# A change to a kernel

A Trainium2 kernel in raw Bass. Each change is traced through the code before it is run; then its result is given, and at the end why.

## The inputs

From the reference program:

~~~python
D_MODEL = 1024
BATCH = 1
SEQ = 512
DEPTH = 2
GRID_W = 64
CTX_LEN = 256
HEAD_DIM = 64
A_HEADS = 8
A_KV_HEADS = 2
B_HEADS = 8
WIN_R = 8
WIN_C = 16
C_HEADS = 4
C_DK = 128
C_DV = 128
CONV_K = 5
CHUNK = 64
Q_BLOCK = 128
D_FF = 4 * D_MODEL
N_BRANCH = 3
ROPE_BASE = 10000.0
EPS = 1e-6
A_Q = A_HEADS * HEAD_DIM
A_KV = A_KV_HEADS * HEAD_DIM
B_W = B_HEADS * HEAD_DIM
C_K = C_HEADS * C_DK
C_V = C_HEADS * C_DV
BRANCH_W = A_Q
IN_SPLITS = (A_Q, A_KV, A_KV, B_W, B_W, B_W, 2 * C_K + C_V, C_V, 2 * C_HEADS, 2 * C_HEADS, N_BRANCH * D_MODEL)
IN_OFFSETS = [int(o) for o in np.cumsum(IN_SPLITS)[:-1]]
N_IN = sum(IN_SPLITS)
F32 = jnp.float32
kernel_name = 'hybrid_dit_gqa_natten_gdelta'
_drawn_inputs = setup_inputs
def setup_inputs(seed: int = 0) -> dict:
    key = jax.random.key(seed)
    ks = jax.random.split(key, 24)
    def nrm(k, shape, scale):
        return scale * jax.random.normal(k, shape, F32)
    def gain(k, shape):
        return 1.0 + 0.02 * jax.random.normal(k, shape, F32)
    dt = jnp.exp(jax.random.uniform(ks[10], (DEPTH, 2, C_HEADS), F32, math.log(1e-3), math.log(1e-1)))
    return {
        'x': nrm(ks[0], (BATCH, SEQ, D_MODEL), 1.0),
        'c': nrm(ks[1], (BATCH, D_MODEL), 1.0),
        'ctx': nrm(ks[2], (BATCH, CTX_LEN, D_MODEL), 1.0),
        'c_ctx': nrm(ks[3], (D_MODEL,), 1.0),
        'w_mod': nrm(ks[4], (DEPTH, D_MODEL, 6 * D_MODEL), 0.5 * D_MODEL ** -0.5),
        'b_mod': nrm(ks[5], (DEPTH, 6 * D_MODEL), 0.01),
        'norm_mix': gain(ks[6], (DEPTH, D_MODEL)),
        'w_in': nrm(ks[7], (DEPTH, D_MODEL, N_IN), D_MODEL ** -0.5),
        'q_norm_a': gain(ks[8], (DEPTH, HEAD_DIM)),
        'k_norm_a': gain(ks[9], (DEPTH, HEAD_DIM)),
        'rpb_b': nrm(ks[11], (DEPTH, B_HEADS, 2 * WIN_R - 1, 2 * WIN_C - 1), 0.1),
        'conv_c': nrm(ks[12], (DEPTH, CONV_K, 2 * C_K + C_V), CONV_K ** -0.5),
        'a_log_c': jnp.log(jax.random.uniform(ks[13], (DEPTH, 2, C_HEADS), F32, 1.0, 16.0)),
        'dt_bias_c': dt + jnp.log(-jnp.expm1(-dt)),
        'o_norm_c': gain(ks[14], (DEPTH, C_DV)),
        'w_branch': nrm(ks[15], (DEPTH, N_BRANCH, BRANCH_W, D_MODEL), BRANCH_W ** -0.5),
        'w_out': nrm(ks[16], (DEPTH, D_MODEL, D_MODEL), D_MODEL ** -0.5),
        'norm_ffn': gain(ks[17], (DEPTH, D_MODEL)),
        'w_ffn1': nrm(ks[18], (DEPTH, D_MODEL, D_FF), D_MODEL ** -0.5),
        'w_ffn2': nrm(ks[19], (DEPTH, D_FF, D_MODEL), D_FF ** -0.5),
        'norm_final': gain(ks[20], (D_MODEL,)),
    }
def setup_inputs(seed=0):
    import zlib
    import numpy as np
    out = dict(_drawn_inputs(seed))
    spreads = {}
    factors = {'b_mod': 2.698,
     'norm_mix': 8.0,
     'q_norm_a': 8.0,
     'k_norm_a': 8.0,
     'rpb_b': 23.861,
     'o_norm_c': 8.0,
     'norm_ffn': 4.414,
     'norm_final': 8.768}
    for name, (base, spread) in spreads.items():
        noise = np.random.default_rng([zlib.crc32(name.encode()), seed]).standard_normal(out[name].shape)
        drawn = base * np.exp(spread * noise) if base else spread * noise
        out[name] = jnp.asarray(drawn.astype(out[name].dtype))
    for name, factor in factors.items():
        out[name] = (out[name] * factor).astype(out[name].dtype)
    return out
~~~

## The kernel

This version passes the check below. Parts that the changes do not touch are left out, as marked.

~~~python
from contextlib import ExitStack
import numpy as np
import concourse.bass as bass
from concourse import mybir
F32 = mybir.dt.float32
F32R = mybir.dt.float32r
ALU = mybir.AluOpType
ACT = mybir.ActivationFunctionType
AX = mybir.AxisListType
P = 128
D = 1024
KC = D // P
LAT, CTX = 512, 256
TOK = LAT + CTX
TT, LT = TOK // P, LAT // P
# ... lines 16 to 53 left out
    pair = (i % HD) // 2
# ... lines 55 to 70 left out
    def mark(self, *key, by=1):
        self.n += by
        self.book[(self.name,) + key] = self.n
        return self.sem, by
    def at(self, *key):
        if self.book["final"]:
            return self.sem, self.book[(self.name,) + key]
        return self.sem, 1
def program(nc, a, out, x_store, skew, bias_rows, z_store, book):
    book["final"] = book.get("final", False)
    with ExitStack() as ctx:
# ... lines 82 to 98 left out
        eps = sb("eps", [P, 2])
# ... lines 100 to 127 left out
        qT, kT = r(0, 4, TOK), r(3072, 4, TOK)
# ... lines 129 to 136 left out
        craw = r(U0, 2, TOK + 8)
        cacc = r(U0 + 2048, 2, TOK + 8)
        csq, crr = r(U0 + 4096, 2, TOK), r(U0 + 6144, 2, TOK)
# ... lines 140 to 147 left out
        gex = sb("gex", [P, TT, 4, 8])
# ... lines 149 to 169 left out
        tiles = ([4, 5, 0, 1, 2, 3], [5, 4, 3, 2, 1, 0])
# ... lines 171 to 173 left out
        later_mods = [(0, cb) for cb in range(4, 12)] + [(1, cb) for cb in range(12)]
        mod_steps = {(4 * n // 3 // 5, 4 * n // 3 % 5): m for n, m in enumerate(later_mods)}
# ... lines 176 to 181 stand in the diff
            return v.unsqueeze(1).to_broadcast([P, C_H, HALF])
        def along(v, n=P):
# ... lines 184 to 196 left out
        act_done, dve_done, pool_done, pe_done = sig("act_done"), sig("dve_done"), sig("pool_done"), sig("pe_done")
# ... lines 198 to 213 left out
        def pair(*key):
            return PS[book.get(("ps",) + key, 0) % 4]
        def free(*key, by=2):
            return ps_free[book.get(("ps",) + key, 0) % 4], by
# ... lines 218 to 301 left out
        def weights(pe, l, name, i=0):
            pe.wait_ge(*pool_done.at("wlo", l, name, i))
            s = where[l, name, i][2] % NSPL
            return slot_view(wh, s, l, name, i), slot_view(wl, s, l, name, i)
# ... lines 306 to 308 left out
        def _(pe):
            turn["n"] = 0
            mm, tr = nc.tensor.matmul, nc.tensor.transpose
            def project(key, w, ntok, rhs=None, kn=KC, m0=0, ready=None, ps=None, done=True):
                (ah, al), (rh, rl) = w, rhs or (hh, hl)
                ps = take(pe, *key)
                for t0, t1 in ((0, LAT), (LAT, TOK))[:1 if ntok == LAT else 2]:
                    for k in range(kn):
                        if ready and t0 == 0:
                            pe.wait_ge(*ready(k))
                        ahk, alk = ah[:, k, m0:m0 + P], al[:, k, m0:m0 + P]
                        mm(ps[:, t0:t1], ahk, rh[:, k, t0:t1], start=(k == 0), stop=False)
                        mm(ps[:, t0:t1], ahk, rl[:, k, t0:t1], start=False, stop=False)
                        last = mm(ps[:, t0:t1], alk, rh[:, k, t0:t1], start=False, stop=(k == kn - 1))
                last.then_inc(*filled(*key))
# ... lines 324 to 435 left out
            def delta_decays(l, s, d):
                pe.wait_ge(*pool_done.at("R", l, s, d))
# ... lines 438 to 452 left out
            def delta_keys(l, s):
                key_products(take(pe, "G", l, s), kT, l, s).then_inc(*filled("G", l, s))
            def delta_queries(l, s):
                key_products(take(pe, "Q", l, s), qT, l, s).then_inc(*filled("Q", l, s))
# ... lines 457 to 462 left out
            def norm(l, which, ntok):
                ps = take(pe, "ss", l, which)
                for k in range(KC):
                    pe.wait_ge(*act_done.at("sq", l, which, k))
                    for t0, t1 in ((0, LAT), (LAT, TOK))[:1 if ntok == LAT else 2]:
                        last = mm(ps[:, t0:t1], ones, sq_n[:, k % 2, t0:t1], start=(k == 0), stop=(k == KC - 1))
# ... lines 469 to 472 left out
            for l in range(DEPTH):
# ... lines 474 to 492 left out
                else:
                    norm(l, "mix", TOK)
# ... lines 495 to 501 stand in the diff
                        gate_project(l, p - 12)
                    if p == 1:
                        project(("baT", l), weights(pe, l, "ba"), TOK)
                        slot_read(l, "ba", 0, "baT", l)
                    if p == 2:
                        pe.wait_ge(*read("baT", l))
                        ps = take(pe, "ba", l)
# ... lines 509 to 515 stand in the diff
                            b = 32 * t
                            mm(ps[:, b:b + 4], cst[:, C_UI:C_UI + P], gt[:, t, 0:4], start=True, stop=True)
                            mm(ps[:, b + 4:b + 8], cst[:, C_LI:C_LI + P], gt[:, t, 4:8], start=True, stop=True)
# ... lines 519 to 523 left out
                        last.then_inc(*filled("gc", l))
                    if p >= 3 and c_order[p - 3] < 8:
# ... lines 526 to 532 stand in the diff
                        turn_values(("ktok", l, p - 5), kT[:, p - 5, :], dve_done.at("l2", l, p - 1), ktok)
                    if 6 <= p < 10:
                        turn_values(("vtok", l, p - 6), vT4[:, p - 6, :], act_done.at("silu", l, p + 2), vtok)
                gate_project(l, 3)
                pe.wait_ge(*read("ktok", l, 3))
# ... lines 538 to 544 stand in the diff
                    for i in range(5):
                        for d in range(2):
# ... lines 547 to 566 left out
                    for d in range(2):
                        pe.wait_ge(*pool_done.at("kbe", l, s, d))
# ... lines 569 to 579 left out
                    for c in range(2):
# ... lines 581 to 586 left out
                        for d in range(2):
                            pe.wait_ge(*pool_done.at("vb", l, s, d))
# ... lines 589 to 601 left out
                        out_wanted = want_out(l, tiles[0][s])
                        o = [so[d][rows[d], 512:1024] for d in range(2)]
                        if out_wanted:
                            for d in range(2):
                                pe.wait_ge(*pool_done.at("qd", l, s, d))
                            for h in range(C_H):
# ... lines 608 to 615 stand in the diff
                        for h in range(C_H):
                            for d in range(2):
# ... lines 618 to 623 left out
                        if out_wanted:
                            for d in range(2):
                                pe.wait_ge(*pool_done.at("AQ", l, s, d))
# ... lines 627 to 632 left out
                for m in range(4):
                    project(("qk", l, m), weights(pe, l, "qa", m), TOK if l == 0 else LAT)
# ... lines 635 to 642 left out
                for m in range(2):
                    project(("qk", l, 4 + m), weights(pe, l, "ka", m), TOK)
                    slot_read(l, "ka", m, "qk", l, 4 + m)
                project(("vaT", l), weights(pe, l, "va"), TOK)
                slot_read(l, "va", 0, "vaT", l)
                turn_values(("va", l), vraw[:, 0, :], read("vaT", l), va)
                for j in range(6):
# ... lines 650 to 652 left out
                    for t0, t1 in ((0, LAT), (LAT, TOK))[:1 if n == LAT else 2]:
                        last = mm(ps[:, t0:t1], blk, asq[:, t0:t1], start=True, stop=True)
# ... lines 655 to 703 left out
        def attention_scalar(eng, l):
            work = att_pairs(l)
            for p in range(len(work) + 2):
                if p < len(work):
                    br, hp, t = work[p]
                    n = key_tiles(br, t) * P
                    for u in range(2):
# ... lines 711 to 716 left out
                        nc.scalar.activation(prob[br][p % 2][:, u, 0:n], score_ps(l, p)[u][:, 0:n], ACT.Exp,
                                             bias=stat[:, sl, 0:1], accum_out=stat[:, sl, 1:2])\
# ... lines 719 to 738 left out
        def _(sp):
# ... lines 740 to 743 left out
            for n, (l, name, i, kn, pieces, _) in enumerate(slots):
# ... lines 745 to 753 left out
                if n >= NRAW:
                    before = slots[n - NRAW][:3]
                    if slots[n - NRAW][5]:
                        sp.wait_ge(*pool_done.at("wlo", *before))
# ... lines 758 to 773 left out
        def _(act):
            A = nc.scalar.activation
            def norm(l, which, ntok):
                for k in range(KC):
# ... lines 778 to 784 left out
                    A(sq_n[:, k % 2, 0:ntok], xT[:, k, 0:ntok], ACT.Square).then_inc(*act_done.mark("sq", l, which, k))
                act.wait_ge(*full("ss", l, which))
                act.wait_ge(*dve_done.at("eps"))
# ... lines 788 to 793 left out
                for k in range(KC):
                    if which == "fin":
                        act.wait_ge(*pool_done.at("hx", l, which, k))
                        A(fin_T[:, k, 0:ntok], ht[:, k % 3, 0:ntok], ACT.Copy, scale=pcols[:, 0, k:k + 1])\
                            .then_inc(*act_done.mark("fin", k))
                    else:
                        act.wait_ge(*dve_done.at("aff", l, which, k))
                        A(hh[:, k, 0:ntok], ht[:, k % 3, 0:ntok], ACT.Copy).then_inc(*act_done.mark("hhi", l, which, k))
            sent = [0]
            def high(l, name, i=0, ahead=2, cap=None):
                last = where[l, name, i][2] + ahead
                last = min(last, len(order) - 1 if cap is None else where[cap][2])
                while sent[0] <= last:
# ... lines 807 to 812 left out
                    A(slot_view(wh, n % NSPL, *slot), w, ACT.Copy).then_inc(*act_done.mark("whi", *slot))
# ... lines 814 to 818 left out
            A(ccol[:, :, 0:2].rearrange("p k c -> p c k"), craw_c[:, :, :], ACT.Silu).then_inc(*act_done.mark("ccol"))
            for l in range(DEPTH):
                nt = TOK if l == 0 else LAT
                if l == 0:
                    for t in range(TT):
                        act.wait_ge(*full("x", t))
                        A(xT[:, :, t * P:t * P + P], pair("x", t)[:, :].rearrange("p (k n) -> p k n", k=KC), ACT.Copy)\
# ... lines 826 to 839 left out
                def silu_gate(l, m):
                    high(l, "z", m, cap=(l, "z", 3))
                    act.wait_ge(*full("z", l, m))
                    A(z_early[:, m, 0:nt], pair("z", l, m)[:, 0:nt], ACT.Silu).then_inc(*free("z", l, m))
                act.wait_ge(*dve_done.at("craw0", l))
                for p in range(15):
                    if p < 12:
                        j = c_order[p]
                        high(l, "c", j, cap=(l, "z", 3))
                        act.wait_ge(*full("c", l, j))
# ... lines 850 to 863 stand in the diff
                    if p == 2:
                        decays(l)
                    if 2 <= p < 14 and c_order[p - 2] < 8:
                        j = c_order[p - 2]
# ... lines 868 to 880 stand in the diff
                silu_gate(l, 3)
                for m in range(4):
# ... lines 883 to 886 left out
                A(gex[:, :, 2:4, :].rearrange("p t a b -> p t (a b)"), gcs[:, :, 16:32], ACT.Exp)\
                    .then_inc(*act_done.mark("gex2", l))
                act.wait_ge(*dve_done.at("gdiff", l))
                A(gex[:, :, 1, :], gtmp[:, :, :], ACT.Exp).then_inc(*act_done.mark("gex1", l))
                def delta_decays(l, s, d):
# ... lines 892 to 894 left out
                    A(flat(wbuf[d]), flat(wbuf[d]), ACT.Exp, scale=-1.0).then_inc(*act_done.mark("W", l, s, d))
# ... lines 896 to 898 left out
                def delta_queries(l, s):
                    if s == 0:
                        act.wait_ge(*z_saved.at(l))
                    act.wait_ge(*full("Q", l, s))
                    for d in range(2):
                        if s:
                            act.wait_ge(*full("so", l, 2 * s - 1, d))
                        A(flat(aqbuf[d]), pair("Q", l, s)[:, 512 * d:512 * d + 256], ACT.Copy)\
                            .then_inc(*free("Q", l, s, by=1))
                def delta_turned(l, s):
                    act.wait_ge(*full("AT", l, s))
                    for d in range(2):
                        A(flat(tbuf[d]), pair("AT", l, s)[:, 512 * d:512 * d + 256], ACT.Copy)\
                            .then_inc(*free("AT", l, s, by=1))
# ... lines 913 to 919 stand in the diff
                            act.wait_ge(*full("pw", l, s, d, i))
                            if i == 0:
                                act.wait_ge(*dve_done.at("A", l, s, d))
                            A(flat(power(d, i)[2]), pair("pw", l, s, d, i)[:, 0:256], ACT.Copy)\
                                .then_inc(*free("pw", l, s, d, i, by=1 if i < 4 else 2))
                    for d in range(2):
                        act.wait_ge(*full("kcd", l, s, d))
                        A(cdbuf[d].rearrange("p c h n -> p c (h n)"),
                          pair("kcd", l, s, d)[:, :].rearrange("p (c n) -> p c n", c=2)[:, :, 0:256], ACT.Copy, scale=-1.0)\
# ... lines 929 to 932 left out
                    for c in range(2):
                        for d in range(2):
                            n, lo = 2 * s + c, 64 * (c if d == 0 else 1 - c)
                            act.wait_ge(*full("vn", l, n))
                            A(flat(vnbuf[d])[lo:lo + 64, :], pair("vn", l, n)[lo:lo + 64, 512 * d:512 * d + 512], ACT.Copy)\
                                .then_inc(*free("vn", l, n, by=1))
                            if s == TT - 1 and 2 * c + d < 3:
# ... lines 940 to 946 stand in the diff
                    act.wait_ge(*full("qk", l, j))
                    A(qk[:, j, 0:n], pair("qk", l, j)[:, 0:n], ACT.Copy).then_inc(*free("qk", l, j))
                    if j == 1:
                        act.wait_ge(*dve_done.at("oss", l))
                        A(small[:, 0:24], small[:, 0:24], ACT.Sqrt, scale=1.0 / P, bias=eps[:, 0:1])\
# ... lines 952 to 954 left out
                A(vraw[:, 0, :], pair("vaT", l)[:, 0:TOK], ACT.Copy).then_inc(*free("vaT", l))
                act.wait_ge(*full("va", l))
                A(flat(va), pair("va", l)[:, 0:TOK], ACT.Copy).then_inc(*free("va", l))
                act.wait_ge(*read("va", l))
                for j in range(6):
# ... lines 960 to 962 left out
                    A(asq[:, 0:n], qk[:, j, 0:n], ACT.Square).then_inc(*act_done.mark("asq", l, j))
                    act.wait_ge(*full("ass", l, j))
                    A(arr[:, 0:n], pair("ass", l, j)[:, 0:n], ACT.Sqrt, scale=1.0 if j < 4 else 1.0 / HD,
                      bias=eps[:, 1:2] if j < 4 else eps[:, 0:1])\
                        .then_inc(*free("ass", l, j))
                    for x in (2 * j, 2 * j + 1):
# ... lines 969 to 971 left out
                        if x < 8:
                            act.wait_ge(*full(name, l, m))
                            dst, sc = (qB, kB)[x // 4][:, m, :], (SCALE, 1.0)[x // 4]
                            A(windowed(dst[:, 0:LAT]),
                              pair(name, l, m)[:, 0:LAT].rearrange("p (r g c) -> p r g c", r=8, g=8), ACT.Copy, scale=sc)\
                                .then_inc(*free(name, l, m, by=2 if n == LAT else 1))
                            if n == TOK:
                                A(dst[:, LAT:TOK], pair(name, l, m)[:, LAT:TOK], ACT.Copy, scale=sc)\
                                    .then_inc(*free(name, l, m, by=1))
                        else:
# ... lines 982 to 984 left out
                            A(windowed(vraw[:, m % 2, 0:LAT]),
                              pair("vbT", l, m)[:, 0:LAT].rearrange("p (r g c) -> p r g c", r=8, g=8), ACT.Copy)\
                                .then_inc(*free("vbT", l, m, by=1))
                            A(vraw[:, m % 2, LAT:TOK], pair("vbT", l, m)[:, LAT:TOK], ACT.Copy)\
                                .then_inc(*free("vbT", l, m, by=1))
                attention_scalar(act, l)
                def branch_high(l, n, k):
                    A(ohi[n][:, k, 0:nt], (oA, oB, oC)[n][:, k, 0:nt], ACT.Copy).then_inc(*act_done.mark("ohi", l, n, k))
# ... lines 993 to 1003 left out
                for k in range(KC):
                    act.wait_ge(*dve_done.at("merge", l, 23))
                    A(hh[:, k, 0:nt], mT[:, k, 0:nt], ACT.Copy).then_inc(*act_done.mark("mhi", l, k))
# ... lines 1007 to 1009 left out
                for j in range(FF // P):
# ... lines 1011 to 1019 left out
                    A(fh[:, j // GF % 2, j % GF, 0:nt], f, ACT.Copy).then_inc(*act_done.mark("fhi", l, j))
# ... lines 1021 to 1026 left out
            for t in range(LT):
                act.wait_ge(*full("fin", t))
                A(r(16384 + 1024 * t, 1024), pair("fin", t)[:, :], ACT.Copy).then_inc(*free("fin", t))
        @block.vector
        def _(dve):
            V = nc.vector
            def inverse_root(l, which, ntok):
                dve.wait_ge(*read("ss", l, which))
                V.reciprocal(rs_n[:, 0:ntok], rs_n[:, 0:ntok]).then_inc(*dve_done.mark("rs", l, which))
            def norm(l, which, ntok):
# ... lines 1037 to 1041 left out
                for k in range(KC + 1):
                    if k < KC:
                        dve.wait_ge(*pool_done.at("hx", l, which, k))
# ... lines 1045 to 1055 left out
            def attention(l):
                work = att_pairs(l)
                for p in range(len(work) + 2):
                    if p < len(work):
# ... lines 1060 to 1062 left out
                        for u in range(2):
                            ps, sl = score_ps(l, p)[u], 2 * (p % 4) + u
                            if br == "B" and t < LT:
                                h = 2 * hp + u
                                dve.wait_ge(*pool_done.at("E", l, h))
                                V.tensor_tensor(ps[:, 0:256], ps[:, 0:256], ebias[:, h % 4, (1, 0, 0, 2)[t], :], ALU.add)\
                                    .then_inc(*dve_done.mark("bias", l, p, u))
                                dve.wait_ge(*dve_done.at("bias", l, p, u))
                            V.tensor_reduce(stat[:, sl, 0:1], ps[:, 0:n], AX.X, ALU.max, negate=True)\
                                .then_inc(*dve_done.mark("max", l, p, u))
                    if 1 <= p <= len(work):
                        sums = stat[:, 2 * ((p - 1) % 4):2 * ((p - 1) % 4) + 2, 1:2]
                        dve.wait_ge(*act_done.at("exp", l, p - 1, 1))
                        V.reciprocal(sums, sums).then_inc(*dve_done.mark("rsum", l, p - 1))
                    if p >= 2:
# ... lines 1078 to 1084 left out
                        V.tensor_tensor(o, ps, inv, ALU.mult).then_inc(*dve_done.mark("o", l, p - 2))
# ... lines 1086 to 1110 left out
            def norm_gain(l, w):
                dve.wait_ge(*read("modT", l, 6 * w + 3))
                V.scalar_tensor_tensor(out=gains[:, l, w, :, :], in0=modcs[:, l, 24 * w + 8:24 * w + 16, :], scalar=1.0,
                                       in1=along(pcols[:, l, R_MIX + 8 * w:R_MIX + 8 * w + 8], 2),
                                       op0=ALU.add, op1=ALU.mult).then_inc(*dve_done.mark("gain", l, w))
            V.memset(eps[:, 0:1], EPS)
            V.memset(eps[:, 1:2], HD * EPS).then_inc(*dve_done.mark("eps"))
            V.memset(ccol[:, :, :], 0.0).then_inc(*dve_done.mark("ccol0"))
            for l in range(DEPTH):
                nt = TOK if l == 0 else LAT
                pcol, modc = pcols[:, l, :], modcs[:, l, :, :]
                if l == 0:
# ... lines 1123 to 1129 left out
                        modulation(0, cb)
                        modulation_columns(0, cb)
# ... lines 1132 to 1138 stand in the diff
                    V.tensor_tensor(gt[:, :, :], pair("ba", l)[:, 0:96].rearrange("p (t n) -> p t n", t=TT)[:, :, 8:16],
                                    abc[:, 1, :].unsqueeze(1).to_broadcast([P, TT, 8]), ALU.add)\
                        .then_inc(*free("ba", l, by=1))
                    dve.wait_ge(*read("ba", l))
                    V.scalar_tensor_tensor(out=gtmp[:, :, :], in0=gt[:, :, :], scalar=-1.0, in1=gt[:, :, :],
                                           op0=ALU.mult, op1=ALU.max).then_inc(*dve_done.mark("absa", l))
# ... lines 1145 to 1151 left out
                    V.scalar_tensor_tensor(out=gt[:, :, :], in0=gt[:, :, :], scalar=-1.0,
                                           in1=abc[:, 0, :].unsqueeze(1).to_broadcast([P, TT, 8]),
                                           op0=ALU.mult, op1=ALU.mult).then_inc(*dve_done.mark("g", l))
                    V.tensor_scalar(nbeta[:, :, :], bg[:, :, 0:8], -1.0, None, ALU.mult)\
# ... lines 1156 to 1158 left out
                V.memset(craw[:, :, :], 0.0).then_inc(*dve_done.mark("craw0", l))
                for p in range(15):
                    if p < 12:
                        j = c_order[p]
# ... lines 1163 to 1168 stand in the diff
                                ins = V.tensor_scalar(cacc[:, j % 2, 0:W], craw[:, j % 2, 0:W], tap, None, ALU.mult)
                            else:
                                dve.wait_ge(*dve_done.at("tap", l, j, q - 1))
                                ins = V.scalar_tensor_tensor(out=cacc[:, j % 2, 0:W], in0=craw[:, j % 2, q:q + W],
                                                             scalar=tap, in1=cacc[:, j % 2, 0:W], op0=ALU.mult, op1=ALU.add)
# ... lines 1174 to 1191 stand in the diff
                            dve.wait_ge(*full(name, l, m))
                            V.tensor_copy(dst[:, :, m * P:m * P + P],
# ... lines 1194 to 1199 left out
                V.tensor_tensor(gex[:, :, 0, :], gex[:, :, 0, :], bg[:, :, 0:8], ALU.mult)\
                    .then_inc(*dve_done.mark("gb", l))
                dve.wait_ge(*z_saved.at(l))
                V.memset(state[:, 0, :, :], 0.0).then_inc(*dve_done.mark("S0", l))
                seen = set()
# ... lines 1205 to 1211 stand in the diff
                def delta_keys(l, s, d):
                    dve.wait_ge(*act_done.at("W", l, s, d))
                    dve.wait_ge(*full("G", l, s))
                    V.tensor_tensor(flat(pbuf[d]), pair("G", l, s)[:, 512 * d:512 * d + 256], flat(wbuf[d]), ALU.mult)\
                        .then_inc(*free("G", l, s, by=1))
                    dve.wait_ge(*(read if d else read_first)("G", l, s))
                    dve.wait_ge(*pool_done.at("MB", l, s, d))
                    V.tensor_tensor(pbuf[d], pbuf[d], p2buf[d], ALU.mult).then_inc(*dve_done.mark("A", l, s, d))
# ... lines 1220 to 1227 left out
                for d in range(2):
                    delta_keys(l, 0, d)
                for s in range(TT):
# ... lines 1231 to 1251 left out
                    for c in range(2):
# ... lines 1253 to 1257 left out
                        for d in range(2):
                            dve.wait_ge(*(pe_done.at("S", l, n, d, 0) if out_wanted else full("so", l, n, d)))
                            dve.wait_ge(*pool_done.at("Sdec", l, n, d))
# ... lines 1261 to 1281 left out
                dve.wait_ge(*pool_done.at("osq", l))
# ... lines 1283 to 1285 left out
                V.reciprocal(small[:, 32:32 + 4 * to], small[:, 0:4 * to]).then_inc(*dve_done.mark("orr", l))
                dve.wait_ge(*dve_done.at("orr", l))
                ov = Otok[:, 0:to, :].rearrange("p t (h n) -> p (t h) n", h=C_H)
                V.tensor_tensor(ov, ov, along(small[:, 32:32 + 4 * to]), ALU.mult).then_inc(*dve_done.mark("onrm", l))
                for t in range(to):
# ... lines 1291 to 1293 left out
                    V.scalar_tensor_tensor(out=oC[:, :, t * P:t * P + P],
                                           in0=pair("oT", l, t)[:, 0:512].rearrange("p (h n) -> p h n", h=C_H),
                                           scalar=pcol[:, R_ONORM:R_ONORM + 1], in1=siluz[:, :, t * P:t * P + P],
                                           op0=ALU.mult, op1=ALU.mult).then_inc(*free("oT", l, t))
                for j in range(6):
                    n = TOK if j >= 4 else nt
                    dve.wait_ge(*read("ass", l, j))
                    V.reciprocal(arr[:, 0:n], arr[:, 0:n]).then_inc(*dve_done.mark("arr", l, j))
                    dve.wait_ge(*dve_done.at("arr", l, j))
                    g = pcol[:, (R_QN if j < 4 else R_KN):(R_QN if j < 4 else R_KN) + 1]
                    V.scalar_tensor_tensor(out=qk[:, j, 0:n], in0=qk[:, j, 0:n], scalar=g, in1=arr[:, 0:n],
                                           op0=ALU.mult, op1=ALU.mult).then_inc(*dve_done.mark("qkn", l, j))
# ... lines 1306 to 1308 left out
                    dve.wait_ge(*pool_done.at("cos", l, j))
# ... lines 1310 to 1328 left out
                for x in range(24):
# ... lines 1330 to 1333 left out
                    V.tensor_tensor(g if n else acc, pair("br", l, x)[:, 0:nt], g, ALU.mult).then_inc(*free("br", l, x))
# ... lines 1335 to 1345 left out
                def residual(key, j, gate):
                    dve.wait_ge(*full(*key))
                    sp_ = spans(nt)
                    for t0, t1, c in sp_:
                        V.scalar_tensor_tensor(out=xT[:, j, t0:t1], in0=pair(*key)[:, t0:t1],
                                               scalar=modc[:, gate + j, c:c + 1], in1=xT[:, j, t0:t1],
                                               op0=ALU.mult, op1=ALU.add).then_inc(*free(*key, by=2 // len(sp_)))
# ... lines 1353 to 1356 left out
                for g in range(NG + 1):
                    if g < NG:
                        for j in range(GF * g, GF * g + GF):
                            f = ftmp[:, j % 2, 0:nt]
                            dve.wait_ge(*read("ff1", l, j))
                            V.tensor_tensor(f, f, f, ALU.mult).then_inc(*dve_done.mark("fsq", l, j))
# ... lines 1363 to 1374 left out
        def _(pool):
# ... lines 1376 to 1401 left out
            def split(l, name, i=0):
# ... lines 1403 to 1405 left out
                G.tensor_tensor(slot_view(wl, n % NSPL, l, name, i), w,
                                slot_view(wh, n % NSPL, l, name, i).bitcast(F32), ALU.subtract)\
                    .then_inc(*pool_done.mark("wlo", l, name, i))
            def normed(l, which, ntok, ks=range(KC)):
                pool.wait_ge(*dve_done.at("rs", l, which))
                for k in ks:
                    if k >= 3:
                        pool.wait_ge(*(act_done.at("fin", k - 3) if which == "fin" else dve_done.at("h", l, which, k - 3)))
                    G.tensor_tensor(ht[:, k % 3, 0:ntok], xT[:, k, 0:ntok], rs_n[:, 0:ntok], ALU.mult)\
                        .then_inc(*pool_done.mark("hx", l, which, k))
            for l in range(DEPTH):
                load_params(l)
            for l in range(DEPTH):
# ... lines 1419 to 1431 left out
                pool.wait_ge(*pool_done.at("hx", l, "mix", KC - 1))
# ... lines 1433 to 1449 left out
                def delta_masks(l, s, d):
                    t = tiles[d][s]
# ... lines 1452 to 1457 left out
                    G.tensor_tensor(rbuf[d], over_heads(masks[m_cum[d]]), along(gt[:, t, 4 * d:4 * d + 4], HALF), ALU.mult)\
                        .then_inc(*pool_done.mark("R", l, s, d))
                def delta_betas(l, s, d):
                    t = tiles[d][s]
                    if s:
                        pool.wait_ge(*full("X", l, s - 1, d, 4))
                    G.tensor_tensor(p2buf[d], over_heads(masks[m_strict[d]]), along(nbeta[:, t, 4 * d:4 * d + 4], HALF),
                                    ALU.mult).then_inc(*pool_done.mark("MB", l, s, d))
                def delta_queries(l, s, d):
                    t = tiles[d][s]
                    pool.wait_ge(*read("bc", l, s, d))
                    G.tensor_tensor(qdbuf[s % 2][d], qT[:, :, t * P:t * P + P].rearrange("p h (c n) -> p c h n", c=2),
                                    qdbuf[s % 2][d], ALU.mult).then_inc(*pool_done.mark("qd", l, s, d))
                    pool.wait_ge(*read("Q", l, s))
                    pool.wait_ge(*act_done.at("W", l, s, d))
                    G.tensor_tensor(aqbuf[d], aqbuf[d], wbuf[d], ALU.mult).then_inc(*pool_done.mark("QW", l, s, d))
                    pool.wait_ge(*pool_done.at("QW", l, s, d))
                    G.tensor_tensor(aqbuf[d], aqbuf[d], over_heads(masks[m_aq[d]]), ALU.mult)\
                        .then_inc(*pool_done.mark("AQ", l, s, d))
                def delta_keys(l, s, d):
                    t = tiles[d][s]
                    if s == 0:
                        pool.wait_ge(*read("vtok", l, 3))
                        pool.wait_ge(*read("ktok", l, 3))
                        pool.wait_ge(*dve_done.at("gb", l))
                        pool.wait_ge(*z_saved.at(l))
                    if s:
                        pool.wait_ge(*full("so", l, 2 * s - 1, d))
                    G.tensor_tensor(kbuf[d], ktok[:, t, :].rearrange("p (h n) -> p h n", h=C_H),
                                    along(gex[:, t, 0, 4 * d:4 * d + 4]), ALU.mult)\
                        .then_inc(*pool_done.mark("kbe", l, s, d))
                    G.tensor_tensor(vbbuf[d], vtok[:, t, :].rearrange("p (h n) -> p h n", h=C_H),
                                    along(bg[:, t, 4 * d:4 * d + 4]), ALU.mult).then_inc(*pool_done.mark("vb", l, s, d))
                def state_decay(l, s, c):
                    for d in range(2):
                        t, cc, n = tiles[d][s], (c if d == 0 else 1 - c), 2 * s + c
                        if n:
                            pool.wait_ge(*full("so", l, n - 1, d))
                        pool.wait_ge(*(read_first("so", l, n - 1, d) if n else dve_done.at("S0", l)))
                        G.tensor_tensor(state[:, (n + 1) % 2, 4 * d:4 * d + 4, :], state[:, n % 2, 4 * d:4 * d + 4, :],
                                        along(gex[:, t, 2 + cc, 4 * d:4 * d + 4]), ALU.mult)\
                            .then_inc(*pool_done.mark("Sdec", l, n, d))
                for d in range(2):
                    delta_masks(l, 0, d)
# ... lines 1502 to 1509 stand in the diff
                        for d in range(2):
                            delta_masks(l, s + 1, d)
                    state_decay(l, s, 0)
                    for d in range(2):
                        t = tiles[d][s]
                        pool.wait_ge(*full("kcd", l, s, d))
                        pool.wait_ge(*act_done.at("gex1", l))
                        G.tensor_tensor(kbuf[d], ktok[:, t, :].rearrange("p (h n) -> p h n", h=C_H),
                                        along(gex[:, t, 1, 4 * d:4 * d + 4]), ALU.mult)\
                            .then_inc(*pool_done.mark("kd", l, s, d))
# ... lines 1520 to 1534 left out
                G.tensor_tensor(osq[:, 0:to, :], Otok[:, 0:to, :], Otok[:, 0:to, :], ALU.mult)\
                    .then_inc(*pool_done.mark("osq", l))
# ... lines 1537 to 1542 left out
                for j in range(6):
# ... lines 1544 to 1546 left out
                    G.tensor_tensor(rtmp[:, 1, :], qk[:, j, 0:LAT], cst[:, C_COS:C_COS + LAT], ALU.mult)\
                        .then_inc(*pool_done.mark("cos", l, j))
# ... lines 1549 to 1555 left out
                def bias_load(h):
                    if h >= 2:
                        pool.wait_ge(*pool_done.at("E", l, h - 2))
# ... lines 1559 to 1561 left out
                def bias(h):
                    pool.wait_ge(*e_in[h % 2].at(l, h))
                    if h >= 4:
                        pool.wait_ge(*dve_done.at("bias", l, na + per * (h // 2 - 2) + LT - 1, h % 2))
# ... lines 1566 to 1571 left out
                    ins.then_inc(*pool_done.mark("E", l, h))
                pool.wait_ge(*skewed.at("rows"))
                for p in range(len(work)):
                    br, hp, t = work[p]
                    if p == na - 1:
# ... lines 1577 to 1579 left out
                        G.memset(eraw[:, :, :, :], 0.0).then_inc(*pool_done.mark("eraw0", l))
                        pool.wait_ge(*pool_done.at("eraw0", l))
# ... lines 1582 to 1630 left out
~~~

## The check

Each version is built for the chip and then run in the instruction-level simulator with its race detector on. The run must end, and the outputs must be finite and agree with the reference within bounds. A version can fail by a data race, a semaphore race, a deadlock, NaN or inf, wrong values, a read of memory that it has not written, or a refusal by the build. The simulator fills memory that was never written with NaN and refuses most reads of bytes that still belong to an earlier tile.

## Change 1, to the kernel above

~~~diff
--- before.py
+++ after.py
@@ -176,6 +176,8 @@
         m_cum, m_strict, m_aq = ("UI", "LI"), ("LS", "US"), ("UI", "LI")
         def want_out(l, t):
             return l == 0 or t < LT
+        def conv_cols(l, j):
+            return TOK if l == 0 or j >= 4 else LAT
         def flat(v):
             return v.rearrange("p a b -> p (a b)")
         def over_heads(v):
@@ -495,7 +497,7 @@
                 for p in range(15):
                     if p < 12:
                         j = c_order[p]
-                        project(("c", l, j), weights(pe, l, "c", j), TOK,
+                        project(("c", l, j), weights(pe, l, "c", j), conv_cols(l, j),
                                 ready=(lambda k: dve_done.at("h", l, "mix", k)) if p == 0 else None)
                         slot_read(l, "c", j, "c", l, j)
                     else:
@@ -509,7 +511,7 @@
                         for t in range(TT):
                             last = tr(ps[:, 16 * t:16 * t + 16], baT[0:16, t * P:t * P + P], ident[0:16, 0:16])
                         last.then_inc(*filled("ba", l))
-                    if p == 4:
+                    if p == 6:
                         pe.wait_ge(*dve_done.at("g", l))
                         ps = take(pe, "gc", l)
                         for t in range(TT):
@@ -526,7 +528,7 @@
                         j = c_order[p - 3]
                         pe.wait_ge(*act_done.at("csq", l, j))
                         ps = take(pe, "css", l, j)
-                        for t0, t1 in ((0, LAT), (LAT, TOK)):
+                        for t0, t1 in ((0, LAT), (LAT, TOK))[:1 if conv_cols(l, j) == LAT else 2]:
                             last = mm(ps[:, t0:t1], ones, csq[:, j % 2, t0:t1], start=True, stop=True)
                         last.then_inc(*filled("css", l, j))
                     if 5 <= p < 9:
@@ -538,7 +540,8 @@
                 for d in range(2):
                     delta_decays(l, 0, d)
                 delta_keys(l, 0)
-                delta_queries(l, 0)
+                if want_out(l, tiles[0][0]):
+                    delta_queries(l, 0)
                 delta_turned(l, 0)
                 for s in range(TT):
                     turned = None
@@ -608,8 +611,10 @@
                                 for d in range(2):
                                     mm(o[d][:, h * P:h * P + P], qdbuf[s % 2][d][:, chunk[d], h, :], S[:, 4 * d + h, :],
                                        start=(h == 0), stop=False)
-                        if s + 1 < TT:
-                            (delta_keys, delta_queries)[c](l, s + 1)
+                        if c == 0 and s + 1 < TT:
+                            delta_keys(l, s + 1)
+                        if c == 1 and s + 1 < TT and want_out(l, tiles[0][s + 1]):
+                            delta_queries(l, s + 1)
                         pe.wait_ge(*read("vn", l, n))
                         for d in range(2):
                             pe.wait_ge(*pool_done.at("kd", l, s, d))
@@ -850,14 +855,21 @@
                         if p >= 2:
                             act.wait_ge(*dve_done.at("conv", l, c_order[p - 2]))
                         ps = pair("c", l, j)
-                        A(craw[:, j % 2, 2:2 + LAT], ps[:, 0:LAT], ACT.Copy).then_inc(*free("c", l, j, by=1))
-                        A(craw[:, j % 2, LAT + 6:TOK + 6], ps[:, LAT:TOK], ACT.Copy).then_inc(*free("c", l, j, by=1))
+                        if conv_cols(l, j) == LAT:
+                            A(craw[:, j % 2, 2:2 + LAT], ps[:, 0:LAT], ACT.Copy).then_inc(*free("c", l, j))
+                        else:
+                            A(craw[:, j % 2, 2:2 + LAT], ps[:, 0:LAT], ACT.Copy).then_inc(*free("c", l, j, by=1))
+                            A(craw[:, j % 2, LAT + 6:TOK + 6], ps[:, LAT:TOK], ACT.Copy).then_inc(*free("c", l, j, by=1))
                     if 1 <= p < 13:
                         j = c_order[p - 1]
                         act.wait_ge(*dve_done.at("conv", l, j))
                         o = (qT, kT, vT4)[j // 4][:, j % 4, :]
-                        A(o[:, 0:LAT], cacc[:, j % 2, 0:LAT], ACT.Silu).then_inc(*act_done.mark("silu0", l, j))
-                        A(o[:, LAT:TOK], cacc[:, j % 2, LAT + 4:TOK + 4], ACT.Silu).then_inc(*act_done.mark("silu", l, j))
+                        if conv_cols(l, j) == LAT:
+                            A(o[:, 0:LAT], cacc[:, j % 2, 0:LAT], ACT.Silu).then_inc(*act_done.mark("silu", l, j))
+                        else:
+                            A(o[:, 0:LAT], cacc[:, j % 2, 0:LAT], ACT.Silu).then_inc(*act_done.mark("silu0", l, j))
+                            A(o[:, LAT:TOK], cacc[:, j % 2, LAT + 4:TOK + 4], ACT.Silu)\
+                                .then_inc(*act_done.mark("silu", l, j))
                     if p == 1:
                         act.wait_ge(*full("baT", l))
                         A(baT[0:16, :], pair("baT", l)[0:16, 0:TOK], ACT.Copy).then_inc(*free("baT", l))
@@ -868,13 +880,16 @@
                         act.wait_ge(*act_done.at("silu", l, j))
                         if j not in (0, 1, 4, 5):
                             act.wait_ge(*full("css", l, j - 2))
-                        A(csq[:, j % 2, :], (qT, kT)[j // 4][:, j % 4, :], ACT.Square).then_inc(*act_done.mark("csq", l, j))
+                        n = conv_cols(l, j)
+                        A(csq[:, j % 2, 0:n], (qT, kT)[j // 4][:, j % 4, 0:n], ACT.Square)\
+                            .then_inc(*act_done.mark("csq", l, j))
                     if p >= 3 and c_order[p - 3] < 8:
                         j = c_order[p - 3]
                         act.wait_ge(*full("css", l, j))
                         if j not in (4, 5):
                             act.wait_ge(*dve_done.at("l2", l, c_order[c_order.index(j) - 2] if j > 5 or j in (2, 3) else 6 + j))
-                        A(crr[:, j % 2, :], pair("css", l, j)[:, 0:TOK], ACT.Sqrt, bias=eps[:, 0:1])\
+                        n = conv_cols(l, j)
+                        A(crr[:, j % 2, 0:n], pair("css", l, j)[:, 0:n], ACT.Sqrt, bias=eps[:, 0:1])\
                             .then_inc(*free("css", l, j))
                     if p >= 12:
                         silu_gate(l, p - 12)
@@ -913,7 +928,8 @@
                 for d in range(2):
                     delta_decays(l, 0, d)
                 delta_turned(l, 0)
-                delta_queries(l, 0)
+                if want_out(l, tiles[0][0]):
+                    delta_queries(l, 0)
                 for s in range(TT):
                     for i in range(5):
                         for d in range(2):
@@ -940,7 +956,8 @@
                                 high(l, "qa", 2 * c + d, ahead=0)
                     if s + 1 < TT:
                         delta_turned(l, s + 1)
-                        delta_queries(l, s + 1)
+                        if want_out(l, tiles[0][s + 1]):
+                            delta_queries(l, s + 1)
                 for j in range(6):
                     n = TOK if j >= 4 else nt
                     high(l, *(("qa", j) if j < 4 else ("ka", j - 4)))
@@ -1132,7 +1149,6 @@
                     params(1)
                     norm_gain(0, 0)
                 norm(l, "mix", TOK)
-                W = TOK + 4
                 def decays(l):
                     dve.wait_ge(*read_first("ba", l))
                     dve.wait_ge(*abc_in.at(l))
@@ -1163,6 +1179,7 @@
                         dve.wait_ge(*read("c", l, j))
                         if p >= 2:
                             dve.wait_ge(*act_done.at("silu", l, c_order[p - 2]))
+                        W = conv_cols(l, j) if conv_cols(l, j) == LAT else TOK + 4
                         for q in range(CONV):
                             tap = pcol[:, R_CONV + 12 * q + j:R_CONV + 12 * q + j + 1]
                             if q == 0:
@@ -1174,18 +1191,19 @@
                             ins.then_inc(*dve_done.mark(*(("tap", l, j, q) if q < CONV - 1 else ("conv", l, j))))
                     if p == 2:
                         decays(l)
-                    if p == 5:
+                    if p == 6:
                         dve.wait_ge(*full("gc", l))
                         V.tensor_copy(gcs[:, :, :], pair("gc", l)[:, 0:32 * TT].rearrange("p (t n) -> p t n", t=TT))\
                             .then_inc(*free("gc", l))
                     if p >= 3 and c_order[p - 3] < 8:
                         j = c_order[p - 3]
-                        x = (qT, kT)[j // 4][:, j % 4, :]
+                        n = conv_cols(l, j)
+                        x = (qT, kT)[j // 4][:, j % 4, 0:n]
                         dve.wait_ge(*read("css", l, j))
-                        V.reciprocal(crr[:, j % 2, :], crr[:, j % 2, :]).then_inc(*dve_done.mark("crr", l, j))
+                        V.reciprocal(crr[:, j % 2, 0:n], crr[:, j % 2, 0:n]).then_inc(*dve_done.mark("crr", l, j))
                         dve.wait_ge(*dve_done.at("crr", l, j))
                         V.scalar_tensor_tensor(out=x, in0=x, scalar=float(P) ** -0.5 if j < 4 else 1.0,
-                                               in1=crr[:, j % 2, :], op0=ALU.mult, op1=ALU.mult)\
+                                               in1=crr[:, j % 2, 0:n], op0=ALU.mult, op1=ALU.mult)\
                             .then_inc(*dve_done.mark("l2", l, j))
                     for name, dst, m in (("ktok", ktok, p - 5), ("vtok", vtok, p - 6)):
                         if 0 <= m < 4:
@@ -1205,7 +1223,8 @@
                 def delta_decays(l, s, d):
                     dve.wait_ge(*full("bc", l, s, d))
                     if s:
-                        dve.wait_ge(*pool_done.at("QW", l, s - 1, d))
+                        last_read = "QW" if want_out(l, tiles[0][s - 1]) else None
+                        dve.wait_ge(*(pool_done.at("QW", l, s - 1, d) if last_read else dve_done.at("A", l, s - 1, d)))
                     V.tensor_tensor(wbuf[d], pair("bc", l, s, d)[:, 256:512].rearrange("p (h n) -> p h n", h=C_H),
                                     along(gcs[:, tiles[d][s], 4 * d:4 * d + 4], HALF), ALU.subtract)\
                         .then_inc(*free("bc", l, s, d, by=1))
@@ -1502,8 +1521,9 @@
                 for d in range(2):
                     delta_betas(l, 0, d)
                 for s in range(TT):
-                    for d in range(2):
-                        delta_queries(l, s, d)
+                    if want_out(l, tiles[0][s]):
+                        for d in range(2):
+                            delta_queries(l, s, d)
                     for d in range(2):
                         delta_keys(l, s, d)
                     if s + 1 < TT:
~~~

### Trace

Step 1, inventory.
- `conv_cols(l, j)`: TOK, except LAT for l=1, j<4 (the query chunks).
- PE `project("c")` and css column loops shorten. The gc block moves from p 4 to p 6, which changes the PSUM pair rotation.
- PE Q products are skipped when `want_out(l, tiles[0][s])` is false, at s=0 and inside the c loop.
- ACT: craw copy, Silu, csq and crr are narrowed, and "c" is released once by 2. `delta_queries` is skipped.
- DVE: W becomes per j, the gcs copy moves to p 6, and reciprocal and l2 are narrowed. The wbuf wait chooses QW or A.
- Pool: `delta_queries` is skipped (qdbuf, aqbuf, and marks qd, QW, AQ).

Step 2, the predicate. `tiles` is ([4,5,0,1,2,3],[5,4,3,2,1,0]). At l=1, s=0 gives tiles 4 and 5, s=1 gives 5 and 4, and s=2 gives 0 and 3. Both directions are context at s=0,1 and latent at s=2..5, so testing `tiles[0][s]` alone is sound. At l=0 it is always true.

Step 3, convolution width. For l=1, j=0, ACT writes craw[2:514]. W=512, so tap q reads craw[q:q+512], and the last (q=4) reads 4..515. Columns 0,1 and 514,515 must be zero. `V.memset(craw[:, :, :], 0.0)` runs each layer, and the full copies of j≥4 write only 2..513 and 518..773. The pads stay zero, so cacc[0:512] equals the old latent result. The first tap writes exactly the columns that the later taps and Silu read.

Step 4, narrowed reads. PE fills ps[:, 0:512], and ACT reads ps[:, 0:LAT]. csq 0:n feeds one css matmul over 0:512, crr 0:n reads it, and the reciprocal and multiply use 0:n. No unwritten column is touched. One matmul stays within one 512-column fp32 bank, as the Trainium skill's PSUM page requires.

Step 5, release counts. `free(*key, by=2)` defaults to 2, while the full branch gives 1+1. Each "c" take therefore totals 2 and `read("c", l, j)` is met at the same value. `silu0` disappears for l=1, j<4, and every printed wait names `silu`.

Step 6, stale qT columns 512..767 at l=1. The printed readers are the PE Q product and Pool `qT[:, :, t * P:t * P + P]`, with t≥4 only at s=0,1. Both are skipped. The ktok turns read kT, which stays full width. Nobody printed reads the stale part.

Step 7, the moved gc and a possible deadlock. The printed hints (4,5 first; 8 silu'd before PE p=6; j=0 following 6) suggest c_order = 4..11, 0..3. Number the takes: p4 c4=0, css=1; p5 c5=2, css=3, ktok0=4; p6 c6=5, gc=6, css=7, ktok1=8, vtok0=9; p7 c7=10, ktok2=11, vtok1=12.
- gc(6) needs c5(2) released, by ACT at p5.
- css(7) needs css(3), ACT p5.
- ktok1(8) needs ktok0(4), DVE p5, whose l2 for j=4 is DVE p3.
- vtok0(9) needs c6, ACT p6.
- c7(10) needs gc(6), DVE p6, which needs read c6 and full gc.

PE issues gc before anything that waits for DVE's p=6 copy, so no cycle forms. The input, `dve_done.at("g", l)`, comes from DVE p=2. The printed gcs users come after the p loop.

Step 8, Q balance. The old tuple issued keys at c=0 and queries at c=1, and the two new ifs do the same. At l=1 the first Q is s=2, issued at s=1, c=1. ACT issues `delta_queries(l, 2)` at the end of s=1, and Pool starts at s=2. All three engines agree on s=2..5, with PE consumers of qd and AQ under `out_wanted`.

Step 9, wbuf. At l=1, DVE decays for s=1 and s=2 cannot wait for QW, so they wait for `dve_done.at("A", l, s - 1, d)`. The printed readers of wbuf at s-1 are ACT's in-place exponential marked W, DVE's G multiply and Pool's QW. QW is absent, the multiply waits for W, and A follows `read`/`read_first("G")`, which the multiply increments. At s=3, last_read concerns s=2, and QW(2) exists. No missing book key appears.

Step 10, the lost ACT wait `z_saved.at(l)`. Could power, cdbuf, vnbuf or aqbuf overwrite z_early before its store at l=1? DVE waits for z_saved before S0, and its A marks follow. ACT waits for `dve_done.at("A", l, s, d)` at i=0 before the first power copy, so everything after is ordered. aqbuf at s=2 also waits `full("so", l, 3, d)`. `delta_turned(0)` always stood before the removed wait.

Step 11, qdbuf. ACT's hidden decay code presumably fills qdbuf and releases half of bc. At s=0,1 nobody multiplies or reads it. Its reuse at s=2 follows bc releases acquired by PE takes; the exact guard is left out.

Step 12, waits Pool loses at l=1, s=0,1: `read("bc")`, `read("Q")`, `act_done.at("W")` and its own `pool_done.at("QW")`. Two users might have leaned on them.
First, `delta_masks(l, s+1, d)` overwrites rbuf, read by PE for bc(s). The lines ahead of its write are left out, so whether they wait on bc cannot be seen.
Second, `state_decay(l, 0, 0)` reads `gex[:, t, 2 + cc, ...]`, written by ACT's gex2. It waits only for S0. The old W wait covered gex2, because W follows gex2 on act_done. Now the chain is S0, behind DVE's gb and z_saved; gb waits for an ACT exponential in left-out lines. If that wait names gex2 or later, this is ordered; if it names only slot 0's exponential, it is a race. Later trips (s≥1) are covered by `act_done.at("gex1", l)`.

Step 13, kbuf, vbbuf and p2buf. `delta_keys` keeps `full("so", l, 2*s-1, d)`, and betas keep `full("X", l, s-1, d, 4)`. The kd write waits for `full("kcd", l, s, d)`. These do not depend on the skipped block. The new slices are ordinary contiguous spans on the same engines, hence legal.

Step 14, weighing. Arithmetic, counts, rotation and the wbuf wait close on printed lines. The residual danger is a data race at l=1, s=0 on Pool, over gex slots 2 and 3 or rbuf, resting on unseen waits. No printed line establishes a failure. The riskiest visible new access is DVE's wbuf overwrite, closed by the wait on A(l, s-1, d). The forecast is a pass, with a data race as the main alternative.

Verdict before the run: it passes the check (chance of passing: 62 in 100).

### Result

The version failed with a data race.

~~~text
RaceCondition: Single-core race (core 0)
READ(gex) without proper synchronization with prior op WRITE(gex) which is Activation instruction #899, but this READ is only synchronized with Activation instructions through #898.
Prior Instruction I-24348 : ACT Activation out=[dt.float32@gex_set+16:[[192, 128], [32, 6], [1, 16]]] in=[dt.float32@gcs_set+16:[[192, 128], [32, 6], [1, 16]], 0, 1, 0] func=ActivationFunctionType.Exp  update:S[act_done]++1
Current Instruction I-30788 :  PL TensorTensor wait:S[dve_done]>=676 out=[dt.float32@R_set+26624:[[27648, 128], [1, 512]]] in=[dt.float32@R_set+25600:[[27648, 128], [1, 512]], dt.float32@gex_set+144:[[192, 128], [1, 4], [0, 128]]] op=AluOpType.mult  update:S[pool_done]++1
~~~

## Trying a fix

Step 12 found it: I-30788 is `state_decay`'s multiply at t=4, slot 2 (offset 144 = 4·32+16), waiting on `S0` at `dve_done` 676. That orders it through Activation #898; I-24348, #899, is `gex2`. The first decay can be made to wait for `gex2` itself.

~~~diff
--- before.py
+++ after.py
@@ -1513,4 +1513,6 @@
                         if n:
                             pool.wait_ge(*full("so", l, n - 1, d))
+                        else:
+                            pool.wait_ge(*act_done.at("gex2", l))
                         pool.wait_ge(*(read_first("so", l, n - 1, d) if n else dve_done.at("S0", l)))
                         G.tensor_tensor(state[:, (n + 1) % 2, 4 * d:4 * d + 4, :], state[:, n % 2, 4 * d:4 * d + 4, :],
~~~

Pool waits for `gex2` before its first decay in each layer, and one activation fills slots 2 and 3, so later decays are covered. ACT issues `gex2` before its delta loop, so no cycle forms, and no count or buffer changes. Pool's `delta_masks(l, 1, d)` stands before the reported read and raised nothing, so `rbuf` is likely guarded. The remaining risk is a later race at s=1 or s=2 behind unseen waits. Chance of passing: 77 in 100.

The patched version passed the check.

The run confirms that the wait for `gex2` closes the race, by the simulator only; the patched version was not run on a chip. It cures the fault and gives up no part of the change. At l=0 the old W wait already held this order, so only l=1 gains any. The wait could also stand in the `if s == 0:` block of Pool's `delta_keys`, where `kbe`, which does not read slots 2 and 3, would wait for it too. That `rbuf` is guarded stays a guess at left-out lines, though no race was reported on it.

## Why change 1 failed

The deciding rule is that a reader on another engine needs a semaphore chain from the writer; the Trainium skill's architecture page calls unsynchronised access to the same memory a real hazard. Before the change, Pool's `act_done.at("W", l, s, d)` gave that chain, as W follows `gex2` on one counter.

On a chip the first decay could read the factors that layer 0 left in slots 2 and 3. It multiplies the state that `S0` has just set to zero, so finite stale factors would still give zero (not run); the checker fails the unordered read whatever the values.

The trace in hindsight. Step 12 found the exact pair and named the lost W wait. Step 14 then dismissed it with "No printed line establishes a failure", leaving open that the `gb` chain might reach `gex2`.

The printed code leaned the other way. `gb` multiplies only `gex[:, :, 0, :]`, so the exponential it needs is likely the slot 0 one. `gex2` is a separate instruction with its own mark, and no printed line waited for that mark. W and `read("Q", l, s)`, whose releases come from ACT copies issued after `gex2`, both covered it, and both stood in the block that the change skips. Step 14 also called DVE's `wbuf` overwrite the riskiest visible access, when this Pool read was the exposed one. That should have put a race above a pass.

The second suspicion in step 12, `rbuf` overwritten after the lost `read("bc")`, is the same in the patched version, which adds nothing for it. The checker did not object there, so it was no fault by the checker's rule.

To carry over. When a change skips a block on one engine under a condition, list the block's waits. For each later read, find another wait that reaches its writer, and for each later write, one that reaches the earlier accesses of the same bytes, on that engine and on any engine that was ordered through it. A mark with no wait of its own, as `gex2` here, may be covered only through a wait for something later, such as a later mark on the same counter.
